# A change to a kernel

A Trainium2 kernel in raw Bass for eight cores. Each change is traced through the code before it is run; then its result is given, and at the end why.

## The inputs

From the reference program:

~~~python
D_MODEL = 1024
BATCH = 1
SEQ = 512
DEPTH = 1
DEC_BATCH = 8
DEC_SEQ = 1
PAST_LEN = 512
PAGE_SIZE = 128
HEAD_DIM = 64
HEADS_PER_GROUP = 4
DIL_GROUPS = ((128, 1), (512, 4), (2048, 16))
N_ATT_GROUPS = len(DIL_GROUPS)
ATT_WIDTH = N_ATT_GROUPS * HEADS_PER_GROUP * HEAD_DIM
ATT_OUT = HEADS_PER_GROUP * HEAD_DIM
QBLOCK = 128
POOL_WINDOWS = (2, 4, 8, 16)
N_POOL_GROUPS = len(POOL_WINDOWS)
POOL_WIDTH = D_MODEL // 2
POOL_GROUP = POOL_WIDTH // N_POOL_GROUPS
POOL_BUF = max(POOL_WINDOWS) - 1
SSM_WIDTH = D_MODEL // 2
SSM_GROUP_CH = 16
SSM_GROUPS = SSM_WIDTH // SSM_GROUP_CH
SSM_STATE = 64
N_BRANCH = 3
IN_COLS = 3 * ATT_WIDTH + POOL_WIDTH + SSM_WIDTH + N_BRANCH * D_MODEL
SPLIT_POINTS = (ATT_WIDTH, 2 * ATT_WIDTH, 3 * ATT_WIDTH,
                3 * ATT_WIDTH + POOL_WIDTH, 3 * ATT_WIDTH + POOL_WIDTH + SSM_WIDTH)
D_FF = ((8 * D_MODEL + 3 * 256 - 1) // (3 * 256)) * 256
ALPHA = (2 * DEPTH) ** 0.25
BETA = (8 * DEPTH) ** -0.25
LN_EPS = 1e-5
~~~

The reference program's inputs, by name, type and shape, before any split over the cores:

~~~text
x_prompt: float32 [1, 512, 1024]
x_sample: float32 [8, 1, 1024]
cache_k_w128: float32 [1, 8, 128, 4, 64]
cache_v_w128: float32 [1, 8, 128, 4, 64]
cache_k_w512: float32 [1, 8, 512, 4, 64]
cache_v_w512: float32 [1, 8, 512, 4, 64]
cache_k_w2048: float32 [1, 8, 512, 4, 64]
cache_v_w2048: float32 [1, 8, 512, 4, 64]
state_pool: float32 [1, 8, 15, 512]
state_ssm_re: float32 [1, 8, 32, 64]
state_ssm_im: float32 [1, 8, 32, 64]
w_in: float32 [1, 1024, 6400]
pool_w: float32 [1, 4, 128, 128]
pool_scale: float32 [1, 512]
ssm_lambda_re: float32 [1, 32, 64]
ssm_lambda_im: float32 [1, 32, 64]
ssm_b_re: float32 [1, 32, 64, 16]
ssm_b_im: float32 [1, 32, 64, 16]
ssm_c_re: float32 [1, 32, 16, 64]
ssm_c_im: float32 [1, 32, 16, 64]
ssm_d: float32 [1, 512]
ssm_log_step: float32 [1, 32]
ssm_w_glu: float32 [1, 512, 512]
w_br_att: float32 [1, 256, 1024]
w_br_pool: float32 [1, 512, 1024]
w_br_ssm: float32 [1, 512, 1024]
w_out: float32 [1, 1024, 1024]
ln1_g: float32 [1, 1024]
ln1_b: float32 [1, 1024]
ffn_w_gate: float32 [1, 1024, 2816]
ffn_w_up: float32 [1, 1024, 2816]
ffn_w_down: float32 [1, 2816, 1024]
ln2_g: float32 [1, 1024]
ln2_b: float32 [1, 1024]
~~~

## The kernel

This version passes the check below. Parts that the changes do not touch are left out, as marked.

~~~python
import math
from contextlib import ExitStack
import numpy as np
import concourse.bass as bass
from concourse import mybir
F32 = mybir.dt.float32
I32 = mybir.dt.int32
ALU = mybir.AluOpType
ACT = mybir.ActivationFunctionType
AX = mybir.AxisListType
P = 128
CORES = 8
D = 1024
SEQ, DEC = 512, 8
KD = D // P
FF = 2816
KF = FF // P
N_GROUPS, HEADS, E = 3, 4, 64
WINDOWS = (128, 512, 2048)
DILATION = (1, 4, 16)
PAST = 512
POOL_W = (2, 4, 8, 16)
PBUF = 15
MIX = 512
ATT = N_GROUPS * HEADS * E
COL_K, COL_V, COL_POOL, COL_SSM, COL_GATE = ATT, 2 * ATT, 3 * ATT, 3 * ATT + MIX, 3 * ATT + 2 * MIX
CH = 8
OWN = SEQ // CH
T = OWN + 1
COLS = SEQ + 1
PARTNER0, OWN0 = SEQ - 2 * OWN, SEQ - OWN
W1 = 2 * OWN + 1
SPLIT = 256
ALPHA = 2.0 ** 0.25
EPS = 1e-5
BIG = 1e30
ROUND = 1.5 * 2.0 ** 23
SLOPE = [[2.0 ** (-8.0 * (HEADS * g + h + 1) / 12) for h in range(HEADS)] for g in range(N_GROUPS)]
KEYS = SEQ + 2 * OWN + OWN
HALF_COLS, QUART = D // 2, D // 4
WIDE = HALF_COLS + QUART
PAIRS = 16
DKEYS = (P, P, PAST // DILATION[2])
DK = sum(DKEYS)
DCOLS = DK + N_GROUPS
TILES = 4
QUAD = P // TILES
KORDER = (0, 4, 1, 5, 2, 6, 3, 7)
FFW = 512
N_FF = -(-FF // FFW)
def group_table():
# ... lines 52 to 55 left out
    out += [("K1", KD, [(win, COL_K + 256 + P * h) for h in range(2)]),
# ... lines 57 to 59 left out
            ("POOL", KD, [(win, COL_POOL + P * g) for g in range(4)])]
    for b, name in ((0, "GA"), (1, "GP"), (2, "GS")):
        out += [(name, KD, [(win, COL_GATE + D * b + P * o) for o in range(8)])]
    for name, w, k in (("BP", "w_br_pool", 4), ("GLU", "ssm_w_glu", 4), ("BA", "w_br_att", 2), ("BS", "w_br_ssm", 4), ("OUT", "w_out", KD)):
# ... lines 64 to 69 left out
GROUPS = group_table()
INDEX = {name: n for n, (name, _, _) in enumerate(GROUPS)}
BLOCKS_OF = {name: k * len(panels) for name, k, panels in GROUPS}
FIRST = {}
for _name, _, _ in GROUPS:
    FIRST[_name] = sum(BLOCKS_OF[n] for n in FIRST)
N_BLOCKS = sum(BLOCKS_OF.values())
CHUNK = 16
N_CHUNKS = N_BLOCKS // CHUNK
assert N_BLOCKS % CHUNK == 0
IN_HALVES = ("Q", "KV2", "GLU")
ROWS = {name: (k, len(panels)) for name, k, panels in GROUPS
        if name in ("GA", "GP", "GS", "BP", "BS", "BA", "OUT", "DN") or name[:2] == "FF"}
TAKEN = {"GA": 6, "GP": 6, "GS": 6}
TAKEN.update({f"FF{i}": 6 for i in range(N_FF)})
TAKEN["DN"] = 18
def k_order(name):
    return KORDER if name == "OUT" or name[:2] == "FF" else tuple(range(ROWS[name][0]))
PANELS, PANEL_OF_CHUNK, TILED_CHUNK, LAST_TILED = {}, {}, {}, {}
TAKEN_CHUNK, LAST_TAKEN = {}, {}
_whole = _halves = 0
for _name, _k, _panels in GROUPS:
    if _name in ROWS:
        assert FIRST[_name] % CHUNK == 0 and BLOCKS_OF[_name] % CHUNK == 0
        for _c in range(FIRST[_name] // CHUNK, (FIRST[_name] + BLOCKS_OF[_name]) // CHUNK):
            TILED_CHUNK[_c] = 1 + max([0, *TILED_CHUNK.values(), *LAST_TILED.values()])
            if _c < (FIRST[_name] + TAKEN.get(_name, 0) * len(_panels)) / CHUNK:
                LAST_TAKEN[_name] = TAKEN_CHUNK[_c] = len(TAKEN_CHUNK) + 1
        if _name == "DN":
            TILED_CHUNK[_c] += 1
        LAST_TILED[_name] = TILED_CHUNK[_c] + (_name in TAKEN and _name != "DN")
    else:
        for _j in range(len(_panels)):
            _whole, _halves = _whole + (_name not in IN_HALVES), _halves + (_name in IN_HALVES)
            for _b in range(_k):
                PANEL_OF_CHUNK[(FIRST[_name] + _j * _k + _b) // CHUNK] = (_whole, _halves)
        PANELS[_name] = (0, _halves) if _name in IN_HALVES else (_whole, 0)
VEC = {}
for _name, _n in (("ln1_g", 8), ("ln1_b", 8), ("ln2_g", 8), ("ln2_b", 8), ("pool_scale", 4), ("ssm_d", 4), ("lam_re", 16),
                  ("lam_im", 16), ("log_step", 16), ("h0_re", 16), ("h0_im", 16), ("rfix", 8)):
    _at = sum(s.stop - s.start for s in VEC.values())
    VEC[_name] = slice(_at, _at + _n)
N_VEC = sum(s.stop - s.start for s in VEC.values())
X_PIECES = 2
X_BLOCKS = KD // X_PIECES
IDLE = {"start": 6, "m": 4, "x1": 4}
AFTER = {"K00": [("bt", 0)], "K01": [("v", 0), ("bt", 1)], "V00": [("v", 1), ("bt", 2)], "K1": [("v", 2)], "Q": [("bt", 3)],
         "KV2": [("v", 3), ("vtok",)], "POOL": [("scores", 0)]}
INSIDE = {("GA", 3): [("scores", 1)], ("GA", 7): [("turn", 0)], ("GP", 3): [("turn", 1), ("dscores",)], ("GP", 7): [("y",)],
          ("GS", 1): [("dturn",)], ("GS", 2): [("pm",)], ("GS", 4): [("pv",)]}
TAKEN_SIDE = {name: n % 2 for n, name in enumerate(TAKEN)}
RING0 = FREE0 = 7
AREAS = {"u": (9, 1), "x": (14, 2), "early": (21, 4)}
LATE_CONSTANTS = 45
def chunk_slots():
    free, slots, n = list(range(RING0)), [], RING0
    starts = {first: count for first, count in AREAS.values()}
    for i in range(N_CHUNKS):
        if i in starts:
            free = list(range(n, n + starts[i])) + free
            n += starts[i]
        slots.append(free.pop(0))
        free.append(slots[-1])
    return slots
def build(nc, io):
    ctx = ExitStack()
    with ctx:
        place = [((nc.sbuf_base + 31) // 32) * 32]
        def region(size):
            where = place[0]
            place[0] += (size + 31) // 32 * 32
            return where
        def at(name, shape, dt=F32, offset=None):
            where = region(4 * int(np.prod(shape[1:]))) if offset is None else offset
            return nc.alloc_sbuf_tensor_at(name, shape, dt, offset=where)
        class Area:
            def __init__(self, size):
                self.start, self.next, self.end = region(size), 0, size
            def at(self, name, shape, dt=F32):
                t = at(name, shape, dt, self.start + self.next)
                self.next += (4 * int(np.prod(shape[1:])) + 31) // 32 * 32
                assert self.next <= self.end, (name, self.next)
                return t
        class Over:
            def __init__(self, start, end):
                self.next, self.end = start, end
            def at(self, name, shape):
                t = at(name, shape, F32, self.next)
                self.next += (4 * int(np.prod(shape[1:])) + 31) // 32 * 32
                assert self.next <= self.end, (name, self.next)
                return t
        ring_slots = [at(f"ring{n}", [P, CHUNK * P]) for n in range(RING0)]
        vec = at("vec", [P, N_VEC])
        ones = at("ones", [P, P])
        small = at("small", [P, 32])
        tg = at("tg", [P, 3, WIDE])
        stat = at("stat", [P, 2, 6])
        rstat = at("rstat", [P, 2, TILES, 6])
        mv = at("mv", [P, 2, 2])
        std_t = at("std_t", [P, 2])
        rstd = at("rstd", [P, 2])
        eye2 = at("eye2", [P, P])
        same = at("same", [P, 2, P])
        mask = at("mask", [P, 2, TILES])
        k_out = tg[:, 2, 0:6 * T].rearrange("p (o t) -> p o t", o=6)
        upool = at("upool", [P, 4, T])
        diff = at("diff", [P, 4, T])
        yp = at("yp", [P, 4, T])
        gel = at("gel", [P, 4, T])
        gtmp = at("gtmp", [P, 4, T])
        both_y = region(4 * 6 * T + 32)
        ys = at("ys", [P, 4, T], F32, both_y)
        ya = at("ya", [P, 2, T], F32, both_y + 4 * 4 * T + 16)
        v_out = at("v_out", [P, 6, T], F32, both_y)
        hfin = at("hfin", [P, 2, PAIRS, 2])
        dsc = at("dsc", [HEADS, DCOLS])
        dbias = at("dbias", [HEADS, DCOLS])
        ring_places = []
        def ring_area(name, where):
            ring_places.extend(where + 4 * CHUNK * P * n for n in range(AREAS[name][1]))
            return where
        u_ssm = at("u_ssm", [P, 4, CH, T], F32, ring_area("u", region(4 * 4 * CH * T)))
        x_t = at("x", [P, KD, COLS], F32, ring_area("x", region(4 * KD * COLS)))
        x = x_t[:, :, :]
        x_own = at("x_own", [P, KD, 5, T])
        u_own = at("u_own", [P, 4, T])
        early = Area(49 * 1024)
        ring_area("early", early.start)
        tail = Over(early.start + 4 * CHUNK * P * AREAS["early"][1], early.start + early.end)
        acc = tail.at("acc", [P, 2, 2 * HALF_COLS])
        g2, b2 = tail.at("g2", [P, WIDE]), tail.at("b2", [P, WIDE])
        ring_slots += [nc.alloc_sbuf_tensor_at(f"ring{RING0 + n}", [P, CHUNK * P], F32, offset=where) for n, where in enumerate(ring_places)]
        par = early.at("par", [P, 34, PAIRS])
        bb = early.at("bb", [P, 2, PAIRS, 16])
        t1 = early.at("t1", [P, 1024])
        t2 = early.at("t2", [P, 1024])
        rot = early.at("rot", [P, 6, 2, PAIRS])
        e = early.at("e", [P, 2, PAIRS, OWN])
        bps = [early.at(f"bp{n}", [P, 2, 4, 16, CH]) for n in range(2)]
        bt = early.at("bt", [P, 2, 4, P])
        ust = [early.at(f"ust{n}", [P, 8, T]) for n in range(4)]
        vsb = early.at("vsb", [P, 4, 2 * T])
        wrot = early.at("wrot", [P, 2, 4, OWN])
        grot = early.at("grot", [P, 2, 4, OWN])
        decay = early.at("decay", [P, 4, OWN])
        hd = early.at("hd", [P, 2, PAIRS])
        cw = at("cw", [P, 2, PAIRS, 32])
        hst = at("hst", [P, 4, 2, 4, T])
        xbar = x_own[:, :, 1:5, :].rearrange("p k g t -> p g k t")
        poolw = at("poolw", [P, 4, P])
        spool = at("spool", [PBUF, MIX])
        sel = at("sel", [PBUF, 4, T])
        ident = at("ident", [P, P])
        q_t = at("q_t", [P, 6, T])
        att = Area(41 * 1024)
        k0, v0 = att.at("k0", [P, 2, COLS]), att.at("v0", [P, 2, COLS])
        k1, v1 = att.at("k1", [P, 2, W1]), att.at("v1", [P, 2, W1])
        k2, v2 = att.at("k2", [P, 2, T]), att.at("v2", [P, 2, T])
        v_tok = att.at("v_tok", [P, 6, 2 * P])
        bias = att.at("bias", [P, 2, KEYS])
        sc = att.at("sc", [P, 2, KEYS])
        pt = att.at("pt", [P, 2, 6 * P])
        kc = att.at("kc", [P, 2, DCOLS])
        cv = att.at("cv", [P, 3, 2 * P])
        qbd = att.at("qbd", [P, N_GROUPS, 2, HEADS])
        vd = att.at("vd", [P, 2, N_GROUPS])
        ptd = att.at("ptd", [P, 3, HEADS])
        late = Over(att.start, att.start + att.end)
        z, wide, m = (late.at(n, [P, WIDE]) for n in ("z", "wide", "m"))
        m_t = late.at("m_t", [P, KD, T])
        xh = late.at("xh", [P, WIDE])
        x1_t = late.at("x1_t", [P, KD, T])
        f_t = late.at("f_t", [P, KF, T])
        yout = late.at("yout", [P, WIDE])
        again = Over(att.start, att.start + 3 * 4 * WIDE)
        ft, fa, fo = (again.at(n, [P, 2, 3 * P]) for n in ("ft", "fa", "fo"))
        assert place[0] <= nc.sbuf_usable_end, place[0]
        ps = ctx.enter_context(nc.psum_tensor("ps", [P, 8, 512], F32))
        sems = {}
        def sem(name):
            if name not in sems:
                sems[name] = ctx.enter_context(nc.semaphore(name))
            return sems[name]
# ... lines 253 to 255 left out
        def wait_tiles(engine, n):
            for q in range(TILES):
                engine.wait_ge(tile_done[q], n)
        def wait_panels(engine, count):
            whole, halves = count
            if whole:
                engine.wait_ge(panel_done, whole)
            if halves:
                for g in range(2):
                    engine.wait_ge(half_done[g], halves)
        def wait_group(engine, name):
            if name in ROWS:
                wait_tiles(engine, LAST_TILED[name])
            else:
                wait_panels(engine, PANELS[name])
        def slot_of(name):
            return INDEX[name] % 2
        def wait_drained(engine, name):
            engine.wait_ge(drained[slot_of(name)], INDEX[name] // 2 + 1)
        def bank(name, n=0):
            return ps[:, 2 * slot_of(name) + n, :]
        def narrow(name, panels, width=T, first=0):
            return bank(name)[:, first:first + panels * width].rearrange("p (o t) -> p o t", o=panels)
        def both_banks(name, width=WIDE):
            return ps[:, 2 * slot_of(name):2 * slot_of(name) + 2, :].rearrange("p b c -> p (b c)")[:, 0:width]
        slots = chunk_slots()
        users = {}
        for i, n in enumerate(slots):
            users.setdefault(n, []).append(i)
        own = x_own[:, :, 0, :]
        def ff_part(name, up):
            if name == f"FF{N_FF - 1}":
                both = ps[:, 2 * slot_of(name):2 * slot_of(name) + 2, 0:2 * P]
                return both[:, :, P * up:P * up + P]
            return both_banks(name).rearrange("p (a s c) -> p a s c", a=3, s=2)[:, :, up, :]
        block = ctx.enter_context(nc.Block())
        @block.sync
        def _(sp):
            def weights(i):
                turn = users[slots[i]].index(i)
                if turn:
                    before = users[slots[i]][turn - 1]
                    if before in TILED_CHUNK:
                        wait_tiles(sp, TILED_CHUNK[before])
                        if before in TAKEN_CHUNK:
                            sp.wait_ge(sem("taken_done"), TAKEN_CHUNK[before])
                    else:
                        wait_panels(sp, PANEL_OF_CHUNK[before])
                elif i == AREAS["u"][0]:
                    for ct in range(4):
                        sp.wait_ge(sem(f"stacked{ct}"), 16 * 8)
                elif i == AREAS["x"][0]:
                    wait_group(sp, "V1")
                    sp.wait_ge(sem("xbar_done"), 1)
                    sp.wait_ge(sem("own_done"), 1)
                elif i == AREAS["early"][0]:
                    sp.wait_ge(sem("h_done"), 4)
                if i == LATE_CONSTANTS:
                    for t, src in ((g2, "g2"), (b2, "b2")):
                        sp.dma_start(t[:, :], io[src]).then_inc(sem("gb_in"), 16)
                sp.dma_start(ring_slots[slots[i]][:, :], io["stream"][i]).then_inc(sem(f"chunk_in{slots[i]}"), 16)
            def stack(ct):
                wait_drained(sp, f"U{ct}")
                sp.wait_ge(sem("stack_zeros"), 1)
                for g in range(8):
                    sp.dma_start(ust[ct][:, g, :], u_ssm[16 * g:16 * g + 16, ct, :, :]).then_inc(sem(f"stacked{ct}"), 16)
            sp.dma_start(vec[:, :], io["vec"]).then_inc(sem("vec_in"), 16)
            weights(0)
            for n in range(X_PIECES):
                sp.dma_start(x[:, X_BLOCKS * n:X_BLOCKS * n + X_BLOCKS, :], io["x"][n]).then_inc(sem(f"x_in{n}"), 16)
            for i in range(1, FREE0):
                weights(i)
            stack(0)
            stack(1)
            weights(FREE0)
            stack(2)
            stack(3)
            for i in range(FREE0 + 1, N_CHUNKS):
                weights(i)
            for n in range(3):
# ... lines 336 to 343 left out
        def _(pool):
            count = [0]
            tt = nc.gpsimd.tensor_tensor
            def link(ins):
                count[0] += 1
                ins.then_inc(sem("pool_seq"), 1)
                pool.wait_ge(sem("pool_seq"), count[0])
            nc.gpsimd.memset(ones[:, :], 1.0)
            nc.gpsimd.memset(small[:, 0:1], EPS)
# ... lines 353 to 377 left out
        def _(pe):
            mm = nc.tensor.matmul
            def tr(out, in_):
                n = in_.partition_size()
                return nc.tensor.transpose(out, in_, ident[0:n, 0:n])
            def moves(name, j, k):
                if name[0] == "U" or name[:2] in ("K0", "V0"):
                    return [(x[:, k, 0:SPLIT], bank(name)[:, 0:SPLIT]), (x[:, k, SPLIT:COLS], bank(name, 1)[:, 0:COLS - SPLIT])]
                if name in ("K1", "V1"):
                    return [(x[:, k, PARTNER0:COLS], bank(name)[:, W1 * j:W1 * j + W1])]
                if name == "POOL":
                    out = bank(name, j // 2)[:, 2 * T * (j % 2):2 * T * (j % 2) + 2 * T]
                    return [(x_own[:, k, 0:j + 2:j + 1, :], out.rearrange("p (n t) -> p n t", n=2))]
                col = gel[:, k, :] if name == "GLU" else own[:, k, :]
                return [(col, bank(name)[:, T * j:T * j + T])]
            def start_group(name):
                n = INDEX[name]
                if n >= 2:
                    pe.wait_ge(drained[n % 2], n // 2)
            def gemm(name, blocks, panels):
                start_group(name)
                for j in range(panels):
                    for k in range(blocks):
                        b = FIRST[name] + j * blocks + k
                        i = b // CHUNK
                        if b % CHUNK == 0:
                            pe.wait_ge(sem(f"chunk_in{slots[i]}"), 16 * (users[slots[i]].index(i) + 1))
                        if name == "U0" and k % X_BLOCKS == 0:
                            pe.wait_ge(sem(f"x_in{k // X_BLOCKS}"), 16)
# ... lines 407 to 422 left out
            def tiled(name):
# ... lines 424 to 435 left out
                for i, k in enumerate(order):
                    b = FIRST[name] + i * panels
                    c = b // CHUNK
                    if b % CHUNK == 0:
                        pe.wait_ge(sem(f"chunk_in{slots[c]}"), 16 * (users[slots[c]].index(c) + 1))
                    if name == "OUT" and i % 4 == 0:
                        pe.wait_ge(sem("mt_act"), 1)
# ... lines 443 to 473 left out
            def residual(name, src):
                for k in range(KD):
                    for g in range(2):
                        q = 2 * (k // 4) + g
                        mm(bank(name)[QUAD * q:QUAD * q + QUAD, P * (k % 4):P * (k % 4) + P], src[:, k, QUAD * g:QUAD * g + QUAD], eye2[:, :],
                           start=k % 4 == 0, stop=False, skip_group_check=True)
                for k in range(KD):
                    q = k // 2
                    mm(bank(name, 1)[QUAD * q:QUAD * q + QUAD, P * (k % 2):P * (k % 2) + P], src[:, k, T - QUAD:T], eye2[:, :],
                       start=k % 2 == 0, stop=False, skip_group_check=True)
            def turn_m():
                pe.wait_ge(sem("m_done"), 1)
                for b in range(2):
                    ins = tr(ps[:, 5, P * b:P * b + P], m[:, HALF_COLS + P * b:HALF_COLS + P * b + P])
                ins.then_inc(sem("m_turned"), 1)
                for n, c in enumerate((4, 6)):
                    pe.wait_ge(sem("m_done"), n + 2)
                    for b in range(2):
                        ins = tr(ps[:, c, P * b:P * b + P], m[:, 2 * P * n + P * b:2 * P * n + P * b + P])
                    ins.then_inc(sem("m_turned"), 1)
            def turn_x():
                pe.wait_ge(sem("xh_done"), 1)
                for b in range(2):
                    ins = tr(ps[:, 5, P * b:P * b + P], xh[:, HALF_COLS + P * b:HALF_COLS + P * b + P])
                ins.then_inc(sem("x_turned"), 1)
                pe.wait_ge(sem("xh_done"), 2)
                for b, c in ((0, 4), (1, 6)):
                    tr(ps[:, c, 0:P], xh[:, P * b:P * b + P]).then_inc(sem("x_turned"), 1)
                wait_drained(pe, "OUT")
                tr(ps[:, 7, 0:P], xh[:, 2 * P:3 * P]).then_inc(sem("x_turned"), 1)
                pe.wait_ge(sem("x1_dve"), 1)
                tr(ps[:, 5, 0:P], xh[:, 3 * P:4 * P]).then_inc(sem("x_turned"), 1)
            def turn_f(i):
                wait_drained(pe, f"FF{i}")
                if i >= 2:
                    pe.wait_ge(sem("ft_done"), i - 1)
                c = 6 + i % 2
                for b in range(3 if i < N_FF - 1 else 2):
                    ins = tr(ps[:, c, P * b:P * b + P], fo[:, i % 2, P * b:P * b + P])
                ins.then_inc(sem("f_turned"), 1)
            def stats(n):
                pe.wait_ge(sem("same_in"), 32)
                pe.wait_ge(sem("stat_done"), n + 1)
                for kind, groups in ((0, 2), (1, TILES)):
                    ins = mm(ps[:, 5, 256 + 32 * kind:256 + 32 * kind + 6 * groups], same[:, kind, :],
                             rstat[:, kind, 0:groups, :].rearrange("p j s -> p (j s)"), start=True, stop=True)
                ins.then_inc(sem("stat_spread"), 1)
            def turn_b(ct):
                pe.wait_ge(sem("powers_done"), ct + 1)
                pe.wait_ge(sem("ident_in"), 16)
                if ct:
                    pe.wait_ge(sem("bt_copied"), ct)
                for n in range(2):
                    for q in range(4):
                        ins = tr(ps[:, 6 + n, P * q:P * q + P], bps[ct % 2][:, n, q, :, :].rearrange("p c s -> p (c s)"))
                ins.then_inc(sem("bt_turned"), 1)
# ... lines 530 to 554 left out
            def scores(hc):
                if hc == 0:
                    pe.wait_ge(sem("vtok_copied"), 1)
                    wait_drained(pe, "KV2")
                    wait_drained(pe, "Q")
                else:
                    pe.wait_ge(sem("scored"), hc)
                for h in range(2):
                    r = slice(64 * h, 64 * h + 64)
                    mm(ps[r, 7, 0:SEQ], q_t[r, hc, 0:OWN], k0[r, hc, 0:SEQ], start=True, stop=True)
                    mm(ps[r, 6, 0:2 * OWN], q_t[r, 2 + hc, 0:OWN], k1[r, hc, 0:2 * OWN], start=True, stop=True)
                    ins = mm(ps[r, 6, 2 * OWN:3 * OWN], q_t[r, 4 + hc, 0:OWN], k2[r, hc, 0:OWN], start=True, stop=True)
                ins.then_inc(sem("s_formed"), 1)
            def turn(hc):
                pe.wait_ge(sem("p_normed"), hc + 1)
                if hc == 0:
                    pe.wait_ge(sem("vtok_copied"), 1)
                else:
                    pe.wait_ge(sem("pt_copied"), hc)
                for kt in range(6):
                    n = OWN if kt == 5 else P
                    ins = tr(ps[0:n, 4 + kt // 4, P * (kt % 4):P * (kt % 4) + P], sc[:, hc, P * kt:P * kt + n])
                ins.then_inc(sem("p_turned"), 1)
            def decode_scores():
                pe.wait_ge(sem("scored"), 2)
                pe.wait_ge(sem("dec_ready"), 1)
                pe.wait_ge(sem("kc_in"), 16)
                c0 = 0
                for g in range(N_GROUPS):
                    for c, n in ((c0, DKEYS[g]), (DK + g, 1)):
                        for hc in range(2):
                            ins = mm(ps[0:HEADS, 6, c:c + n], qbd[:, g, hc, :], kc[:, hc, c:c + n], start=hc == 0, stop=hc == 1)
                    c0 += DKEYS[g]
                ins.then_inc(sem("ds_formed"), 1)
            def decode_turn():
                pe.wait_ge(sem("dp_normed"), 1)
                for kt in range(3):
                    n = P if kt < 2 else DCOLS - 2 * P
                    tr(ps[0:n, 7, HEADS * kt:HEADS * kt + HEADS], dsc[:, P * kt:P * kt + n])
                for hc in range(2):
                    ins = mm(ps[32:32 + N_GROUPS, 7, P + P * hc:2 * P + P * hc], vd[:, hc, :], ident[:, :], start=True, stop=True)
                ins.then_inc(sem("dp_turned"), 1)
            def ssm_out():
                pe.wait_ge(sem("dmax_done"), 1)
                pe.wait_ge(sem("h_done"), 4)
                for ct in range(4):
                    for n in range(2):
                        for q in range(4):
                            ins = mm(ps[32 * q:32 * q + 32, 6, T * ct:T * ct + T], cw[:, n, 4 * ct + q, :], hst[:, ct, n, q, :],
                                     start=n == 0, stop=n == 1)
                            if ct == 3 and n == 1:
                                ins.then_inc(sem("y_formed"), 1)
# ... lines 607 to 625 left out
            def pool_map():
                pe.wait_ge(sem("pt_copied"), 2)
                wait_drained(pe, "POOL")
                pe.wait_ge(sem("poolw_in"), 16)
                for g in range(4):
                    ins = mm(ps[:, 5, T * g:T * g + T], poolw[:, g, :], diff[:, g, :], start=True, stop=True)
                ins.then_inc(sem("pm_formed"), 1)
            def keep_warm(n):
                pe.wait_ge(sem("ones_set"), 1)
                for _ in range(n):
                    mm(ps[:, 6, 0:4 * T], ones[:, :], x_own[:, 0, 0:4, :].rearrange("p g t -> p (g t)"), start=True, stop=True)
            def warm_up():
                pe.wait_ge(sem("ones_set"), 1)
                for _ in range(IDLE["start"]):
                    mm(ps[:, 6, 0:P], ones[:, :], ones[:, :], start=True, stop=True)
# ... lines 641 to 645 left out
            for name, blocks, panels in GROUPS:
# ... lines 647 to 659 left out
                else:
                    gemm(name, blocks, len(panels))
                for s in AFTER.get(name, []):
                    todo[s[0]](*s[1:])
            stats(1)
        @block.scalar
        def _(act):
            A = nc.scalar.activation
            def load(dst, src, name):
                act.dma_start(dst, src).then_inc(sem(name), 16)
# ... lines 670 to 692 left out
            def drain(name):
# ... lines 694 to 700 left out
                    A(u_ssm[:, n, CH - 1, OWN:T], bank(name, 1)[:, COLS - SPLIT - 1:COLS - SPLIT], ACT.Copy)
                    A(u_own[:, n, :], bank(name, 1)[:, OWN0 - SPLIT:COLS - SPLIT], ACT.Copy).then_inc(done, 1)
                elif name[:2] in ("K0", "V0"):
                    dst, n = {"K": k0, "V": v0}[name[0]], int(name[-1])
                    A(dst[:, n, 0:SPLIT], bank(name)[:, 0:SPLIT], ACT.Copy)
                    A(dst[:, n, SPLIT:COLS], bank(name, 1)[:, 0:COLS - SPLIT], ACT.Copy).then_inc(done, 1)
                elif name in ("K1", "V1"):
                    A((k1 if name == "K1" else v1)[:, :, :], narrow(name, 2, W1), ACT.Copy).then_inc(done, 1)
                elif name == "KV2":
                    A(k2[:, :, :], narrow(name, 2), ACT.Copy)
                    A(v2[:, :, :], narrow(name, 2, T, 2 * T), ACT.Copy).then_inc(done, 1)
                elif name == "Q":
                    A(q_t[:, :, :], narrow(name, 6), ACT.Copy).then_inc(done, 1)
                elif name == "POOL":
                    both = ps[:, 2 * slot_of(name):2 * slot_of(name) + 2, 0:4 * T].rearrange("p b (g w) -> p b g w", g=2)
                    A(upool[:, :, :].rearrange("p (b g) t -> p b g t", g=2), both[:, :, :, 0:T], ACT.Copy)
                    A(diff[:, :, :].rearrange("p (b g) t -> p b g t", g=2), both[:, :, :, T:2 * T], ACT.Copy).then_inc(done, 1)
                elif name[0] == "G" and name != "GLU":
                    A(tg[:, "APS".index(name[1]), :], both_banks(name), ACT.Tanh, scale=0.5).then_inc(done, 1)
                elif name == "GLU":
                    A(gtmp[:, :, :], narrow(name, 4), ACT.Tanh, scale=0.25).then_inc(done, 1)
            def bt_copy(ct):
                act.wait_ge(sem("bt_turned"), ct + 1)
                if ct:
                    for g in range(2):
                        act.wait_ge(sem(f"v_formed{g}"), ct)
                A(bt[:, :, :, :].rearrange("p n q s -> p n (q s)"), ps[:, 6:8, :], ACT.Copy).then_inc(sem("bt_copied"), 1)
            def v_copy(ct):
                for g in range(2):
                    act.wait_ge(sem(f"v_formed{g}"), ct + 1)
                if ct:
                    act.wait_ge(sem("v_used"), ct)
                A(vsb[:, :, :].rearrange("p (b q) c -> p b (q c)", b=2), ps[:, 4:6, 0:4 * T], ACT.Copy).then_inc(sem("v_copied"), 1)
            def vtok_copy():
                act.wait_ge(sem("vtok_turned"), 1)
                A(v_tok[:, 0:4, :].rearrange("p (b k) c -> p b (k c)", b=2), ps[:, 4:6, :], ACT.Copy)
                A(v_tok[:, 4, :], ps[:, 6, 0:2 * P], ACT.Copy)
                A(v_tok[0:OWN, 5, :], ps[0:OWN, 6, 2 * P:4 * P], ACT.Copy).then_inc(sem("vtok_copied"), 1)
            def exp(hc):
                act.wait_ge(sem("max_done"), hc + 1)
                A(sc[:, hc, :], sc[:, hc, :], ACT.Exp, bias=small[:, 4 + hc:5 + hc], scale=E ** -0.5,
                  accum_out=small[:, 8 + hc:9 + hc]).then_inc(sem("exp_done"), 1)
            def turned(hc):
                act.wait_ge(sem("p_turned"), hc + 1)
                A(pt[:, hc, 0:4 * P], ps[:, 4, :], ACT.Copy)
                A(pt[:, hc, 4 * P:5 * P], ps[:, 5, 0:P], ACT.Copy)
                A(pt[0:OWN, hc, 5 * P:6 * P], ps[0:OWN, 5, P:2 * P], ACT.Copy).then_inc(sem("pt_copied"), 1)
            def decode_exp():
                act.wait_ge(sem("dmax_done"), 1)
                A(dsc[:, :], dsc[:, :], ACT.Exp, bias=small[0:HEADS, 12:13], scale=E ** -0.5,
                  accum_out=small[0:HEADS, 13:14]).then_inc(sem("dexp_done"), 1)
            def decode_turned():
                act.wait_ge(sem("dp_turned"), 1)
                n = DCOLS - 2 * P
                A(ptd[:, 0:2, :], ps[:, 7, 0:2 * HEADS].rearrange("p (k h) -> p k h", k=2), ACT.Copy)
                A(ptd[0:n, 2, :], ps[0:n, 7, 2 * HEADS:3 * HEADS], ACT.Copy)
                A(cv[32:32 + N_GROUPS, 2, :], ps[32:32 + N_GROUPS, 7, P:3 * P], ACT.Copy).then_inc(sem("dp_copied"), 1)
            def ya_copy():
                act.wait_ge(sem("pv_formed"), 2)
                act.wait_ge(sem("kv_sent"), 32)
                A(ya[:, :, :], ps[:, 4, 0:2 * T].rearrange("p (o t) -> p o t", o=2), ACT.Copy).then_inc(sem("ya_done"), 1)
            def gelu():
                act.wait_ge(sem("gel_in"), 1)
                A(gtmp[:, :, :], gtmp[:, :, :], ACT.Tanh, scale=math.sqrt(2 / math.pi)).then_inc(sem("gel_tanh"), 1)
            def std(n):
                A(small[:, 16:17], small[:, 0:1], ACT.Sqrt)
                act.wait_ge(sem("var_done"), n + 1)
                A(std_t[:, :], mv[:, :, 1], ACT.Sqrt, bias=small[:, 0:1]).then_inc(sem("std_done"), 1)
            def m_copy():
                act.wait_ge(sem("m_turned"), 2)
                A(m_t[:, :, 0:OWN].rearrange("p (h b) t -> p b h t", h=2)[:, 0:2],
                  ps[:, 4, 0:2 * P].rearrange("p (b h t) -> p b h t", b=2, h=2), ACT.Copy).then_inc(sem("mt_act"), 1)
            def x1_copy():
                for b, c in ((0, 4), (2, 7)):
                    act.wait_ge(sem("x_turned"), b + 2)
                    for h in range(2):
                        k = 4 * h + b
                        g, s = (vec[:, VEC[f"ln1_{v}"]][:, k:k + 1] for v in "gb")
                        ins = A(x1_t[:, k, 0:OWN], ps[:, c, OWN * h:OWN * h + OWN], ACT.Identity, bias=s, scale=g)
                    ins.then_inc(sem("x1_act"), 1)
            def f_tanh(i):
                name = f"FF{i}"
                wait_group(act, name)
                if i >= 2:
                    wait_drained(act, f"FF{i - 2}")
                src = ff_part(name, 0)
                dst = ft[:, i % 2, 0:src.shape[1] * P].rearrange("p (a c) -> p a c", c=P)
                A(dst, src, ACT.Tanh, scale=0.5).then_inc(sem("f_tanh"), 1)
# ... lines 789 to 800 left out
            def send_kv():
                for n, name in enumerate(("out_k", "out_v")):
                    act.wait_ge(sem("kv_packed"), n + 1)
                    act.dma_start(io[name], (k_out, v_out)[n][:, :, :]).then_inc(sem("kv_sent"), 16)
            def send_rest():
                wait_drained(act, "POOL")
                act.dma_start(io["out_pool"], upool[:, :, :]).then_inc(sem("pool_sent"), 16)
                act.wait_ge(sem("h_done"), 4)
                act.dma_start(io["out_h"], hfin[:, :, :, :]).then_inc(sem("h_sent"), 16)
            for step in ("U0", (loads, 0), "U1", (loads, 1), "U2", (loads, 2), "U3", (loads, 3), "K00", (bt_copy, 0), "K01", (v_copy, 0),
                         (bt_copy, 1), "V00", (v_copy, 1), (bt_copy, 2), "V01", "K1", (v_copy, 2), "V1", "Q", (bt_copy, 3), "KV2", (v_copy, 3),
                         (vtok_copy,), "POOL", (exp, 0), (exp, 1), "GA", (send_kv,), (turned, 0), (turned, 1), (decode_exp,),
                         "GP", (gelu,), (send_rest,), (decode_turned,), (ya_copy,), "GS", "GLU"):
                if isinstance(step, str):
# ... lines 815 to 825 left out
            std(1)
            act.wait_ge(sem("kv_sent"), 32)
            act.wait_ge(sem("pool_sent"), 16)
            act.wait_ge(sem("h_sent"), 16)
        @block.vector
        def _(dve):
            V = nc.vector
            count = [0]
            told = {}
            def link(ins):
                count[0] += 1
                ins.then_inc(sem("dve_seq"), 1)
                dve.wait_ge(sem("dve_seq"), count[0])
            def tell(ins, name):
                told[name] = told.get(name, 0) + 1
                ins.then_inc(sem(name), 1)
                dve.wait_ge(sem(name), told[name])
            def cmul(out_r, out_i, a, s_r, s_i, conj, u, w, part):
                tt = V.tensor_tensor
                tt(u, a, s_r, ALU.mult)
                link(tt(w, a, s_i, ALU.mult))
                tt(out_r, part(u, 0), part(w, 1), ALU.add if conj else ALU.subtract)
                link(tt(out_i, part(u, 1), part(w, 0), ALU.subtract if conj else ALU.add))
            LR, LI, ST, MAG, RED, RHALF, SIN, SHALF = range(8)
            (TMP, TMP2, TMP3, COS, CFR, CFI, LBR, LBI, L2R, L2I, L4R, L4I, L8R, L8I, PR, PI, A8, TH, KI, NUM, NUM2,
             W1_, W2_, W3_, W4_) = range(8, 33)
            def v(n):
                return par[:, n, :]
            def cmul_par(out, a, b, conj):
                s_r, s_i = (v(b + n).unsqueeze(1).broadcast_to([P, 2, PAIRS]) for n in range(2))
                cmul(v(out), v(out + 1), par[:, a:a + 2, :], s_r, s_i, conj, par[:, W1_:W1_ + 2, :], par[:, W3_:W3_ + 2, :],
                     lambda x, n: x[:, n, :])
            def tt(out, a, b, op):
                link(V.tensor_tensor(v(out), v(a), v(b), op))
            def unit_square():
                both = par[:, PR:PR + 2, :]
                V.tensor_tensor(par[:, TMP:TMP + 2, :], both, both, ALU.mult)
                tt(TMP3, PR, PI, ALU.mult)
                V.tensor_tensor(v(PR), v(TMP), v(TMP2), ALU.subtract)
                link(V.tensor_scalar(v(PI), v(TMP3), 2.0, None, ALU.mult))
                link(V.tensor_tensor(par[:, TMP:TMP + 2, :], both, both, ALU.mult))
                tt(TMP, TMP, TMP2, ALU.add)
                link(V.tensor_scalar(v(TMP), v(TMP), -0.5, 1.5, ALU.mult, ALU.add))
                link(V.tensor_tensor(both, both, v(TMP).unsqueeze(1).broadcast_to([P, 2, PAIRS]), ALU.mult))
            def params():
                def ts(out, a, s1, s2, o1, o2):
                    link(V.tensor_scalar(v(out), v(a), s1, s2, o1, o2))
                def stt(out, a, s, b, o1, o2):
                    link(V.scalar_tensor_tensor(v(out), v(a), s, v(b), o1, o2))
                def exp(out, a):
                    ts(a, a, -87.0, 88.0, ALU.max, ALU.min)
                    ts(TMP, a, math.log2(math.e), ROUND, ALU.mult, ALU.add)
                    ts(TMP, TMP, -ROUND, None, ALU.add, ALU.bypass)
                    stt(TMP2, TMP, -0.693359375, a, ALU.mult, ALU.add)
                    stt(TMP2, TMP, 2.12194440e-4, TMP2, ALU.mult, ALU.add)
                    ts(TMP3, TMP2, 1 / 5040.0, None, ALU.mult, ALU.bypass)
                    for d in (720.0, 120.0, 24.0, 6.0, 2.0, 1.0):
                        stt(TMP3, TMP3, 1 / d, TMP2, ALU.add, ALU.mult)
                    link(V.tensor_scalar(v(KI).bitcast(I32), v(TMP), 127.0, 2.0 ** 23, ALU.add, ALU.mult))
                    stt(out, TMP3, 1.0, KI, ALU.add, ALU.mult)
# ... lines 886 to 942 left out
            def rotations():
                for k in range(6):
                    link(V.tensor_copy(rot[:, k, :, :], par[:, PR:PR + 2, :]))
                    if k < 5:
                        unit_square()
# ... lines 948 to 960 left out
            def scan(ct):
                aq = slice(4 * ct, 4 * ct + 4)
                link(V.tensor_copy(decay[:, :, :], par[:, A8, aq].unsqueeze(2).broadcast_to([P, 4, OWN])))
                link(V.memset(decay[:, :, 0:1], 0.0))
                dve.wait_ge(sem("v_copied"), ct + 1)
                w1, w2 = (x[:, 0:8 * OWN].rearrange("p (n q c) -> p n q c", n=2, q=4) for x in (t1, t2))
                e_r, e_i = (e[:, n, aq, :].unsqueeze(1).broadcast_to([P, 2, 4, OWN]) for n in range(2))
                both = vsb[:, :, :].rearrange("p q (n c) -> p n q c", n=2)
                h = hst[:, ct]
                V.tensor_tensor(h[:, :, :, OWN:T], hd[:, :, aq].unsqueeze(3), both[:, :, :, OWN:T], ALU.add)
                cmul(wrot[:, 0], wrot[:, 1], both[:, :, :, 0:OWN], e_r, e_i, True, w1, w2, lambda x, n: x[:, n])
                for n in range(2):
                    ins = V.tensor_tensor_scan(grot[:, n].rearrange("p q c -> p (q c)"), decay[:, :, :].rearrange("p q c -> p (q c)"),
                                               wrot[:, n].rearrange("p q c -> p (q c)"), 0.0, ALU.mult, ALU.add)
                tell(ins, "v_used")
                cmul(h[:, 0, :, 0:OWN], h[:, 1, :, 0:OWN], grot[:, :, :, :], e_r, e_i, False, w1, w2, lambda x, n: x[:, n])
                tell(V.tensor_copy(hfin[:, :, aq, :], h[:, :, :, OWN - 1:T]), "h_done")
            def scores(hc):
                dve.wait_ge(sem("s_formed"), hc + 1)
                V.tensor_tensor(sc[:, hc, 0:SEQ], ps[:, 7, :], bias[:, hc, 0:SEQ], ALU.add)
                tell(V.tensor_tensor(sc[:, hc, SEQ:KEYS], ps[:, 6, 0:KEYS - SEQ], bias[:, hc, SEQ:KEYS], ALU.add), "scored")
                link(V.reduce_max(small[:, 2 + hc:3 + hc], sc[:, hc, :], AX.X))
                tell(V.tensor_scalar(small[:, 4 + hc:5 + hc], small[:, 2 + hc:3 + hc], -E ** -0.5, None, ALU.mult), "max_done")
            def normalise(hc):
                dve.wait_ge(sem("exp_done"), hc + 1)
                link(V.reciprocal(small[:, 6 + hc:7 + hc], small[:, 8 + hc:9 + hc]))
                tell(V.tensor_scalar(sc[:, hc, :], sc[:, hc, :], small[:, 6 + hc:7 + hc], None, ALU.mult), "p_normed")
            def decode():
                r = slice(0, HEADS)
                dve.wait_ge(sem("ds_formed"), 1)
                link(V.tensor_tensor(dsc[:, :], ps[r, 6, 0:DCOLS], dbias[:, :], ALU.add))
                link(V.reduce_max(small[r, 11:12], dsc[:, :], AX.X))
                tell(V.tensor_scalar(small[r, 12:13], small[r, 11:12], -E ** -0.5, None, ALU.mult), "dmax_done")
                dve.wait_ge(sem("dexp_done"), 1)
                link(V.reciprocal(small[r, 14:15], small[r, 13:14]))
                tell(V.tensor_scalar(dsc[:, :], dsc[:, :], small[r, 14:15], None, ALU.mult), "dp_normed")
            def gelu():
                dve.wait_ge(sem("y_formed"), TILES)
                for ct in range(4):
                    c = VEC["ssm_d"].start + ct
                    ins = V.scalar_tensor_tensor(gel[:, ct, :], u_own[:, ct, :], vec[:, c:c + 1], ps[:, 6, T * ct:T * ct + T],
                                                 ALU.mult, ALU.add)
                link(ins)
                link(V.tensor_tensor(gtmp[:, :, :], gel[:, :, :], gel[:, :, :], ALU.mult))
                link(V.tensor_scalar(gtmp[:, :, :], gtmp[:, :, :], 0.044715, 1.0, ALU.mult, ALU.add))
                tell(V.tensor_tensor(gtmp[:, :, :], gtmp[:, :, :], gel[:, :, :], ALU.mult), "gel_in")
                dve.wait_ge(sem("gel_tanh"), 1)
                tell(V.scalar_tensor_tensor(gel[:, :, :], gtmp[:, :, :], 1.0, gel[:, :, :], ALU.add, ALU.mult), "gel_done")
            def pool_scale():
                dve.wait_ge(sem("pm_formed"), 1)
                s = vec[:, VEC["pool_scale"]].unsqueeze(2).broadcast_to([P, 4, T])
                V.tensor_tensor(yp[:, :, :], ps[:, 5, 0:4 * T].rearrange("p (o t) -> p o t", o=4), s, ALU.mult).then_inc(sem("yp_done"), 1)
            def glu():
                wait_drained(dve, "GLU")
                tell(V.scalar_tensor_tensor(ys[:, :, :], gtmp[:, :, :], 1.0, gel[:, :, :], ALU.add, ALU.mult), "ys_done")
            def branch(name):
                wait_group(dve, name)
                n = "APS".index(name[1])
                wait_drained(dve, ("GA", "GP", "GS")[n])
                done = drained[slot_of(name)]
                if name == "BP":
                    dve.wait_ge(sem("pv_formed"), 2)
                    dve.wait_ge(sem("kv_sent"), 32)
                    V.scalar_tensor_tensor(z[:, :], tg[:, n, :], 1.0, both_banks(name), ALU.add, ALU.mult).then_inc(done, 1)
                    wait_drained(dve, name)
                if name == "BA":
                    V.scalar_tensor_tensor(wide[:, :], tg[:, n, :], 1.0, both_banks(name), ALU.add, ALU.mult).then_inc(done, 1)
                    wait_drained(dve, name)
                    link(V.tensor_tensor(z[:, :], wide[:, :], z[:, :], ALU.add))
                if name == "BS":
                    for i, part in enumerate(PARTS):
                        ins = V.scalar_tensor_tensor(wide[:, part], tg[:, n, part], 1.0, both_banks(name)[:, part], ALU.add, ALU.mult)
                        if i < 2:
                            link(ins)
# ... lines 1035 to 1038 left out
            PARTS = (slice(HALF_COLS, WIDE), slice(0, QUART), slice(QUART, HALF_COLS))
            def decode_column(ready, src, dst):
                dve.wait_ge(sem(ready), 1)
                view = src.rearrange("p (b q r) -> p q b r", b=2, q=TILES)[:, :, :, QUAD - 1]
                return view, dst[:, :, T - 1].rearrange("p (q b) -> p q b", q=TILES)
            def m_copy():
                view, dst = decode_column("m_turned", ps[:, 5, 0:2 * P], m_t)
                V.tensor_copy(dst, view).then_inc(sem("mt_dve"), 1)
                dve.wait_ge(sem("m_turned"), 3)
                V.tensor_copy(m_t[:, :, 0:OWN].rearrange("p (h b) t -> p b h t", h=2)[:, 2:4],
                              ps[:, 6, 0:2 * P].rearrange("p (b h t) -> p b h t", b=2, h=2)).then_inc(sem("mt_dve"), 1)
            def moments(n, name):
                dve.wait_ge(sem("same_in"), 32)
                wait_group(dve, name)
                V.bn_stats(stat[:, 0, :], bank(name)[:, 0:HALF_COLS])
                link(V.bn_stats(stat[:, 1, :], bank(name, 1)[:, 0:QUART]))
                tell(V.tensor_tensor(rstat[:, :, :, :], stat[:, :, :].unsqueeze(2).broadcast_to([P, 2, TILES, 6]),
                                     mask[:, :, :].unsqueeze(3).broadcast_to([P, 2, TILES, 6]), ALU.mult), "stat_done")
                dve.wait_ge(sem("stat_spread"), n + 1)
                V.bn_aggr(mv[:, 0, :], ps[:, 5, 256:256 + 12])
                tell(V.bn_aggr(mv[:, 1, :], ps[:, 5, 288:288 + 24]), "var_done")
            def inverse(n):
                dve.wait_ge(sem("std_done"), n + 1)
                link(V.reciprocal(rstd[:, :], std_t[:, :]))
# ... lines 1063 to 1084 left out
            def swiglu(i):
                name = f"FF{i}"
                dve.wait_ge(sem("f_tanh"), i + 1)
                wait_group(dve, name)
                gate, up = ff_part(name, 0), ff_part(name, 1)
                a = gate.shape[1]
                t_, s_, o_ = (t[:, i % 2, 0:a * P].rearrange("p (a c) -> p a c", c=P) for t in (ft, fa, fo))
                link(V.scalar_tensor_tensor(s_, t_, 1.0, gate, ALU.add, ALU.mult))
                if i >= 2:
                    dve.wait_ge(sem("f_turned"), i - 1)
                V.tensor_tensor(o_, s_, up, ALU.mult).then_inc(drained[slot_of(name)], 1)
            def take(name, first, last):
                blocks, panels = ROWS[name]
                n, side, src = P * panels, TAKEN_SIDE[name], {"D": f_t, "F": x1_t, "G": own}[name[0]]
                if name == "GA":
                    dve.wait_ge(sem("own_done"), 1)
                for i, k in list(enumerate(k_order(name)))[first:last]:
                    b = FIRST[name] + i * panels
                    c = b // CHUNK
                    if b % CHUNK == 0 or i == first:
                        dve.wait_ge(sem(f"chunk_in{slots[c]}"), 16 * (users[slots[c]].index(c) + 1))
                    if name == "DN" and k % 4 == 0:
                        dve.wait_ge(sem("ft_done"), k // 4 + 1)
                    w = ring_slots[slots[c]][:, P * (b % CHUNK):P * (b % CHUNK) + n]
                    out, token = acc[:, side, 0:n], src[:, k, T - 1:T]
                    if i == 0:
                        older = list(TAKEN).index(name) - 2
                        if older >= 0:
                            wait_group(dve, list(TAKEN)[older])
                        ins = V.tensor_scalar(out, w, token, None, ALU.mult)
                    else:
                        ins = V.scalar_tensor_tensor(out, w, token, out, ALU.mult, ALU.add)
                    if (b + panels) % CHUNK == 0 or i == TAKEN[name] - 1:
                        tell(ins, "taken_done")
                    else:
# ... lines 1120 to 1134 left out
                def step(s):
                    c = P * (s % 4) + OWN * (s // 4)
                    return x[:, :, c:c + OWN]
                def total(g, w=slice(0, OWN)):
                    return xbar[:, g, :, w]
# ... lines 1140 to 1212 left out
        at = 0
# ... lines 1214 to 1232 left out
def build_program(nc):
    shapes = {"stream": [N_CHUNKS, P, CHUNK * P], "x": [X_PIECES, P, X_BLOCKS, COLS], "vec": [P, N_VEC], "b": [P, 2, PAIRS, 16],
              "c": [P, 2, PAIRS, 32], "ident": [P, P], "spool": [PBUF, MIX], "sel": [PBUF, 4, T],
              "poolw": [P, 4, P], "bias": [P, 2, KEYS], "dbias": [HEADS, DCOLS], "kc": [P, 2, DK], "cv": [P, 3, 2 * P],
              "same": [P, 2, P], "mask": [P, 2, TILES], "g2": [P, WIDE], "b2": [P, WIDE]}
    outs = {"out_k": [P, 6, T], "out_v": [P, 6, T], "out_pool": [P, 4, T], "out_h": [P, 2, PAIRS, 2], "out_y": [P, HALF_COLS],
            "out_yd": [TILES, QUART]}
    io = {n: nc.dram_tensor(n, s, F32, kind="ExternalInput").ap() for n, s in shapes.items()}
    io.update({n: nc.dram_tensor(n, s, F32, kind="ExternalOutput").ap() for n, s in outs.items()})
    build(nc, io)
def by_feature(a, rows=P):
    a = np.asarray(a)
    if a.ndim == 1:
        return a.reshape(-1, rows).T
    return a.T.reshape(-1, rows, a.shape[0]).transpose(1, 0, 2)
# ... lines 1248 to 1253 left out
    def pairs(s):
        return np.asarray(s).reshape(PAIRS, P).T
# ... lines 1256 to 1270 left out
    keys, values = [], np.zeros((P, 3, 2 * P), np.float32)
# ... lines 1272 to 1281 left out
def weight_stream(a):
    blocks = []
    for name, k, panels in GROUPS:
        if name in ROWS:
            by_panel = [a[w][0][:, c:c + P].reshape(k, 1, P, P) for w, c in panels]
            blocks.append(np.concatenate(by_panel, axis=1)[list(k_order(name))].reshape(-1, P, P))
        else:
            for w, c in panels:
                blocks.append(a[w][0][:, c:c + P].reshape(k, P, P))
    s = np.concatenate(blocks).reshape(N_CHUNKS, CHUNK, P, P)
    return np.ascontiguousarray(s.transpose(0, 2, 1, 3).reshape(N_CHUNKS, P, CHUNK * P))
# ... lines 1293 to 1300 left out
    def joined(name):
        return np.stack([r.results[c][name] for c in range(CORES)])
    def tokens(t):
        t = t.transpose(3, 0, 2, 1).reshape(T, CORES, -1)
        return t[:OWN].reshape(SEQ, -1), t[OWN]
# ... lines 1306 to 1323 left out
~~~

## The check

Each version is built for the chip and then run in the instruction-level simulator with its race detector on. The run must end, and the outputs must be finite and agree with the reference within bounds. A version can fail by a data race, a semaphore race, a deadlock, NaN or inf, wrong values, a read of memory that it has not written, or a refusal by the build. The simulator fills memory that was never written with NaN and refuses most reads of bytes that still belong to an earlier tile. The race detector takes semaphore waits and drains, with what follows from them, as order. Queue order serves between TensorE's matmuls and transposes, except in the row-tile case below; on another engine it does not order a compute instruction's write after an earlier compute instruction's read, whatever the distance. It also counts as data races, when nothing orders them, two engines on one PSUM bank and 32-partition quadrant, reads included; two matmuls from different row tiles of one tiling mode into one bank and quadrant; and two Pool instructions in which different Q7 cores both read or both write the same 16 partitions, the cores being counted from each operand's start partition. A wait on an engine's compute instruction covers its earlier compute instructions. Most reads of SBUF or PSUM bytes last written under another tensor's name are refused, padding included.

## Change 1, to the kernel above

~~~diff
--- before.py
+++ after.py
@@ -118,8 +118,10 @@
 INSIDE = {("GA", 3): [("scores", 1)], ("GA", 7): [("turn", 0)], ("GP", 3): [("turn", 1), ("dscores",)], ("GP", 7): [("y",)],
           ("GS", 1): [("dturn",)], ("GS", 2): [("pm",)], ("GS", 4): [("pv",)]}
 TAKEN_SIDE = {name: n % 2 for n, name in enumerate(TAKEN)}
-RING0 = FREE0 = 7
-AREAS = {"u": (9, 1), "x": (14, 2), "early": (21, 4)}
+RING0 = 7
+BRIEF = {"tg": 7, "sc": 8}
+FREE0 = RING0 + len(BRIEF)
+AREAS = {"u": (10, 1), "x": (15, 2), "early": (21, 4)}
 LATE_CONSTANTS = 45
 def chunk_slots():
     free, slots, n = list(range(RING0)), [], RING0
@@ -128,9 +130,13 @@
         if i in starts:
             free = list(range(n, n + starts[i])) + free
             n += starts[i]
-        slots.append(free.pop(0))
-        free.append(slots[-1])
+        if i in BRIEF.values():
+            slots.append(BRIEF_SLOT + list(BRIEF.values()).index(i))
+        else:
+            slots.append(free.pop(0))
+            free.append(slots[-1])
     return slots
+BRIEF_SLOT = RING0 + sum(count for _, count in AREAS.values())
 def build(nc, io):
     ctx = ExitStack()
     with ctx:
@@ -162,7 +168,8 @@
         vec = at("vec", [P, N_VEC])
         ones = at("ones", [P, P])
         small = at("small", [P, 32])
-        tg = at("tg", [P, 3, WIDE])
+        tg_place = region(4 * 3 * WIDE)
+        tg = at("tg", [P, 3, WIDE], F32, tg_place)
         stat = at("stat", [P, 2, 6])
         rstat = at("rstat", [P, 2, TILES, 6])
         mv = at("mv", [P, 2, 2])
@@ -171,12 +178,13 @@
         eye2 = at("eye2", [P, P])
         same = at("same", [P, 2, P])
         mask = at("mask", [P, 2, TILES])
-        k_out = tg[:, 2, 0:6 * T].rearrange("p (o t) -> p o t", o=6)
         upool = at("upool", [P, 4, T])
         diff = at("diff", [P, 4, T])
         yp = at("yp", [P, 4, T])
-        gel = at("gel", [P, 4, T])
-        gtmp = at("gtmp", [P, 4, T])
+        both_gel = region(4 * 8 * T + 32)
+        gel = at("gel", [P, 4, T], F32, both_gel)
+        gtmp = at("gtmp", [P, 4, T], F32, both_gel + 4 * 4 * T + 16)
+        k_out = at("k_out", [P, 6, T], F32, both_gel)
         both_y = region(4 * 6 * T + 32)
         ys = at("ys", [P, 4, T], F32, both_y)
         ya = at("ya", [P, 2, T], F32, both_y + 4 * 4 * T + 16)
@@ -227,8 +235,11 @@
         k2, v2 = att.at("k2", [P, 2, T]), att.at("v2", [P, 2, T])
         v_tok = att.at("v_tok", [P, 6, 2 * P])
         bias = att.at("bias", [P, 2, KEYS])
+        sc_place = att.start + att.next
         sc = att.at("sc", [P, 2, KEYS])
         pt = att.at("pt", [P, 2, 6 * P])
+        ring_slots += [nc.alloc_sbuf_tensor_at(f"brief_{name}", [P, CHUNK * P], F32, offset=where)
+                       for name, where in (("tg", tg_place), ("sc", sc_place))]
         kc = att.at("kc", [P, 2, DCOLS])
         cv = att.at("cv", [P, 3, 2 * P])
         qbd = att.at("qbd", [P, N_GROUPS, 2, HEADS])
@@ -716,6 +727,8 @@
                     A(upool[:, :, :].rearrange("p (b g) t -> p b g t", g=2), both[:, :, :, 0:T], ACT.Copy)
                     A(diff[:, :, :].rearrange("p (b g) t -> p b g t", g=2), both[:, :, :, T:2 * T], ACT.Copy).then_inc(done, 1)
                 elif name[0] == "G" and name != "GLU":
+                    if name == "GA":
+                        wait_panels(act, PANEL_OF_CHUNK[BRIEF["tg"]])
                     A(tg[:, "APS".index(name[1]), :], both_banks(name), ACT.Tanh, scale=0.5).then_inc(done, 1)
                 elif name == "GLU":
                     A(gtmp[:, :, :], narrow(name, 4), ACT.Tanh, scale=0.25).then_inc(done, 1)
@@ -976,6 +989,8 @@
                 cmul(h[:, 0, :, 0:OWN], h[:, 1, :, 0:OWN], grot[:, :, :, :], e_r, e_i, False, w1, w2, lambda x, n: x[:, n])
                 tell(V.tensor_copy(hfin[:, :, aq, :], h[:, :, :, OWN - 1:T]), "h_done")
             def scores(hc):
+                if hc == 0:
+                    wait_panels(dve, PANEL_OF_CHUNK[BRIEF["sc"]])
                 dve.wait_ge(sem("s_formed"), hc + 1)
                 V.tensor_tensor(sc[:, hc, 0:SEQ], ps[:, 7, :], bias[:, hc, 0:SEQ], ALU.add)
                 tell(V.tensor_tensor(sc[:, hc, SEQ:KEYS], ps[:, 6, 0:KEYS - SEQ], bias[:, hc, SEQ:KEYS], ALU.add), "scored")
@@ -996,6 +1011,7 @@
                 tell(V.tensor_scalar(dsc[:, :], dsc[:, :], small[r, 14:15], None, ALU.mult), "dp_normed")
             def gelu():
                 dve.wait_ge(sem("y_formed"), TILES)
+                dve.wait_ge(sem("kv_sent"), 32)
                 for ct in range(4):
                     c = VEC["ssm_d"].start + ct
                     ins = V.scalar_tensor_tensor(gel[:, ct, :], u_own[:, ct, :], vec[:, c:c + 1], ps[:, 6, T * ct:T * ct + T],
~~~

### Trace

1. The hunks in order.
 - Constants: RING0 stays 7, `BRIEF = {"tg": 7, "sc": 8}`, FREE0 becomes 9, and the areas start at chunks 10, 15 and 21 in place of 9, 14 and 21.
 - `chunk_slots`: chunks 7 and 8 take slots from BRIEF_SLOT on, outside the free list.
 - `tg` is placed at a named region.
 - `k_out` leaves `tg[:, 2]` and overlays `gel` and `gtmp`, which now share one region.
 - Two ring tensors, `brief_tg` and `brief_sc`, are laid over `tg` and over `sc`/`pt`.
 - ACT waits for chunk 7's panels before GA's tanh.
 - DVE waits for chunk 8's panels before `scores(0)`.
 - DVE waits for `kv_sent` 32 in `gelu`.

2. Slot numbers. BRIEF_SLOT = 7 + (1 + 2 + 4) = 14. `ring_slots` has 7 ring tensors, then `ring_places` adds u (7), x (8, 9) and early (10 to 13), then the briefs are 14 and 15. Chunk 7 gets 14 = `tg`, chunk 8 gets 15 = `sc`. The list order agrees with the order of BRIEF. BRIEF_SLOT is a module global set before `build` calls the function.

3. Loop by hand. Chunks 0 to 6 take slots 0 to 6, and the free list is again [0..6]. Chunk 9 takes 0. At 10 slot 7 is put in front and taken. Chunks 11 to 14 take 1, 2, 3, 4. At 15 slots 8 and 9 go in front: 15 takes 8, 16 takes 9. Chunks 17 to 20 take 5, 6, 0, 7. Chunks 21 to 24 take 10 to 13, and 25 takes 1. Chunk 25 therefore follows chunk 11; in the old table chunk 25 took slot 3, which chunk 11 held too. Chunk 19 follows 9 and 20 follows 10, as in the old table. From 19 on the reuse distances are the old ones, so the tiled and taken waits keep their distance.

4. Do the area waits still sit on first users? In `weights`, `turn` is 0 for chunk 10 (slot 7), which meets the `stacked` waits; for 15 (slot 8), which waits for V1, `xbar_done` and `own_done`; and for 21, which waits for `h_done` 4. Chunk 16 (slot 9) has turn 0 without a wait, but SP has already passed chunk 15's waits. Briefs have turn 0 and need no wait if their bytes are unused before.

5. SP order. Chunks 1 to 8 go out without waits, then `stack(0)`, `stack(1)`, `weights(9)`, `stack(2)`, `stack(3)`, then 10 on. Chunk 9 replaces chunk 0 (U0 and U1 panels), and those panels need only chunk 0 and `x`, both issued. The u area opens at chunk 10, behind all four stacks. Can SP stick? U2 to V1 need chunks 1 to 5, already issued, so no cycle forms here.

6. What are chunks 7 and 8? `group_table` is partly left out, but the ACT step list and the sizes agree: U0 to U3 32 blocks, K00 to V01 32, K1 and V1 32, so Q starts at block 96, chunk 6. `narrow(name, 6)` gives Q six panels of 8 blocks: chunk 7 is panels 2 and 3, chunk 8 panels 4 and 5. Q is in IN_HALVES, so PANEL_OF_CHUNK[7] = (12, 4) and [8] = (12, 6). The later assignment in the loop overwrites the earlier, so the value is the last panel of the chunk.

7. `brief_tg` bytes. A chunk is 16*128*4 = 8192 bytes; `tg` is 4*3*768 = 9216. The overlay stays inside. It reaches into `tg[:, 2]`, which `k_out` has left. GA's tanh now waits `panel_done` 12 and both `half_done` at 4, so the PE reads of `brief_tg` are over before the first write. GP and GS are later on ACT, behind that same wait. Each tanh writes a full 768 columns under the name `tg` before `branch` reads `tg[:, n, :]`; stale names are covered there.

8. `brief_sc` bytes. `sc` is 2*704*4 = 5632, exactly 176*32, and `pt` is 6144. The overlay covers all of `sc` and 2560 bytes of `pt`, that is `pt[:, 0, 0:640]`. `kc` begins 11776 past `sc_place`, beyond 8192. `bias` ends before `sc`. DVE waits (12, 6) and then `s_formed`, itself a later PE instruction, before writing `sc`. For each hc, columns 0:512 and 512:704 are written on all partitions before the max and exp read them.

9. `pt` against the brief: is any of `pt[:, 0, 0:640]` left under the old name? `turned(0)` writes 0:512 and 512:640 on all 128 partitions. Only 640:768 is written on 64 partitions, and the brief does not reach it. The writes follow `p_turned`, from PE transposes later than Q. Closed by `A(pt[:, hc, 4 * P:5 * P], ps[:, 5, 0:P], ACT.Copy)`.

10. `k_out` bytes. `both_gel` is 4*8*65+32 = 2112 bytes. `gel` takes 0 to 1040, `gtmp` 1056 to 2096, `k_out` 0 to 1560. The former two regions came to 1056 each, so the total space is unchanged. `k_out[:, :, :]` is valid on the tensor as on the old view.

11. Does `gelu` overwrite `k_out` before its DMA read it? `send_kv` issues two DMAs of +16 on `kv_sent`; the DVE wait of 32 means both are complete, as the Trainium skill states that only the full increment shows that all data landed. DVE's first write of `gel` and of `gtmp` follows that wait. ACT's tanh on `gtmp` follows `gel_in`, and the GLU tanh follows later on ACT. `gel` and `gtmp` are both wholly rewritten before being read under their names.

12. Can the new wait close a cycle? `send_kv` needs `kv_packed`, whose producer is left out. ACT's `decode_exp` and `gelu` come after `send_kv`. DVE's `decode` waits `dexp_done`, which needs ACT to have passed `send_kv`. PE's `ssm_out` waits `dmax_done` from `decode`, and `gelu` waits `y_formed`, so the decode scores precede `gelu`. Already in the old kernel DVE waited in `gelu` for `gel_tanh`, which ACT issues after `send_kv`; packing cannot lie behind `gelu` on DVE. The DMA completions are independent of DVE, so the wait resolves.

13. Removed order: GS's tanh no longer overwrites `k_out`; `ya_copy` keeps its `kv_sent` wait for `v_out`. Whether an unprinted part (averages, params, core_constants) uses `gel` or `gtmp` as scratch before packing cannot be seen; the printed uses start in `gelu`. The same holds for an early touch of `tg` or `sc`.

14. Semaphores: `chunk_in14` and `chunk_in15` are new, one increment of 16 each, waited by PE at blocks 112 and 128 as 16*1. Nothing else increments them.

15. Weighing. No printed line yields a fault. The riskiest new access is DVE's write of `gel` over `k_out`, closed by `dve.wait_ge(sem("kv_sent"), 32)`; next is the GA tanh over `brief_tg`, closed by the chunk 7 panel wait. The forecast is a pass, with the remaining doubt in unprinted users of the shared bytes.

Verdict before the run: it passes the check (chance of passing: 86 in 100).

### Result

The version passed the check. It also gave the right result on a Trainium2 chip.

## Why change 1 passed

A near version deadlocked:

~~~text
DeadlockException: Deadlock detected!
simulate(): machine quiescent with 29 timeline(s) still parked — deadlock:
  core 0 I-185: parked on SemWait { wait: SyncWait { sync_type: semaphore, id: 124, ant_name: Some("stacked2"), wait_mode: sem_ge_imm, wait_value: Some(128), wait_reg: None }, receive_overhead_ns: 0 }
  core 0 I-2152: parked on SemWait { wait: SyncWait { sync_type: semaphore, id: 149, ant_name: Some("v_formed0"), wait_mode: sem_ge_imm, wait_value: Some(3), wait_reg: None }, receive_overhead_ns: 4 }
[cut]
~~~

From that version to this one:

~~~diff
--- before.py
+++ after.py
@@ -122,5 +122,5 @@
 BRIEF = {"tg": 7, "sc": 8}
 FREE0 = RING0 + len(BRIEF)
-AREAS = {"u": (9, 1), "x": (15, 2), "early": (21, 4)}
+AREAS = {"u": (10, 1), "x": (15, 2), "early": (21, 4)}
 LATE_CONSTANTS = 45
 def chunk_slots():
~~~

The easiest break is the sync queue's own order. It runs `weights` for chunks 1 to FREE0-1 = 8, then `stack(0)`, `stack(1)`, `weights(FREE0)`, `stack(2)`, `stack(3)`. The first chunk of the u area must wait for all four stacks: `elif i == AREAS["u"][0]:` waits `stacked0` to `stacked3` at 16*8 = 128. FREE0 is now 9.

With the u area at chunk 9, `weights(9)` would have turn 0 in slot 7 and wait for `stacked2` and `stacked3`, whose DMAs the same queue issues only afterwards. The near version's message shows that: I-185 parked on `stacked2` at 128. The second line, `v_formed0` at 3, is likely ACT's `v_copy(2)`, starved downstream.

`AREAS = {"u": (10, 1), ...}` prevents it. Chunk 9 then takes slot 0 with turn 1 and waits only for chunk 0's panels, while chunk 10 comes after `stack(3)`. The rule comes from the code: an in-order queue cannot wait for what it issues later.

The overlays hold too. GA's tanh waits for chunk 7's panels, `scores(0)` for chunk 8's, and `gelu` for `kv_sent` 32 before overwriting `k_out`, for which the Trainium skill's DMA page says that only the full increment shows the data landed.

The trace in hindsight. Step 5 decided it: it walked the queue and set chunk 10 "behind all four stacks", which is the point the near version breaks. Steps 3 and 6 recount correctly (chunk 9 in slot 0, chunk 25 in slot 1 after chunk 11; panels (12, 4) and (12, 6)). Step 6 inferred the group order from the ACT step list, because `group_table` is partly left out. Step 12 inferred where packing lies, and step 13 left open whether unprinted code uses `gel`, `gtmp`, `tg` or `sc` early. The simulator pass settles those doubts for the checker; the right result on the chip is separate evidence.

To carry over. When a prefetch count such as FREE0 moves the point where a queue issues a chunk, recheck that the waits attached to that chunk number are not for DMAs that the same queue issues after it.
